# A change to a kernel

A Trainium2 kernel in Tile. Each change is traced through the code before it is run; then its result is given, and at the end why.

## The inputs

From the reference program:

~~~python
D_MODEL = 1024
BATCH = 1
SEQ = 512
DEPTH = 2
CHUNK = 64
N_MEM = 256
D_MIX = D_MODEL
D_A = D_MIX // 2
D_B = D_MIX - D_A
HGRN_KDIM = 128
HGRN_HEADS = D_A // HGRN_KDIM
HGRN_VDIM = D_A // HGRN_HEADS
POOL_WINDOWS = (2, 4, 8, 16)
POOL_GROUPS = len(POOL_WINDOWS)
POOL_CH = D_B // POOL_GROUPS
D_IN = 4 * D_A + D_B
D_FF = ((8 * D_MODEL // 3) + 127) // 128 * 128
XA_HEADS = 4
XA_HEAD_DIM = D_MODEL // XA_HEADS
EPS = 1e-6
kernel_name = 'hymba_hgrn2_pool_macaron_memxattn'
_drawn_inputs = setup_inputs
def setup_inputs(seed: int = 0) -> dict:
    key = jax.random.key(seed)
    ks = jax.random.split(key, 24)
    f32 = jnp.float32
    def nrm(k, shape, scale):
        return jax.random.normal(k, shape, f32) * scale
    def gain(k, shape):
        return 1.0 + 0.1 * jax.random.normal(k, shape, f32)
    L, D, F = DEPTH, D_MODEL, D_FF
    return {
        'x': nrm(ks[0], (BATCH, SEQ, D), 1.0),
        'mem': nrm(ks[1], (BATCH, N_MEM, D), 1.0),
        'ffn1_norm': gain(ks[2], (L, D)),
        'ffn1_w1': nrm(ks[3], (L, D, F), D ** -0.5),
        'ffn1_w3': nrm(ks[4], (L, D, F), D ** -0.5),
        'ffn1_w2': nrm(ks[5], (L, F, D), F ** -0.5),
        'mix_norm': gain(ks[6], (L, D)),
        'w_in': nrm(ks[7], (L, D, D_IN), D ** -0.5),
        'lb_logits': nrm(ks[8], (L, D_A), 1.0),
        'hgrn_norm': gain(ks[9], (L, D_A)),
        'pool_w': nrm(ks[10], (L, POOL_GROUPS, POOL_CH, POOL_CH), POOL_CH ** -0.5),
        'pool_scale': gain(ks[11], (L, D_B)),
        'w_out': nrm(ks[12], (L, D_MIX, D), D_MIX ** -0.5),
        'xa_norm': gain(ks[13], (L, D)),
        'mem_norm': gain(ks[14], (L, D)),
        'xa_wq': nrm(ks[15], (L, D, D), D ** -0.5),
        'xa_wkv': nrm(ks[16], (L, D, 2 * D), D ** -0.5),
        'xa_wo': nrm(ks[17], (L, D, D), D ** -0.5),
        'ffn2_norm': gain(ks[18], (L, D)),
        'ffn2_w1': nrm(ks[19], (L, D, F), D ** -0.5),
        'ffn2_w3': nrm(ks[20], (L, D, F), D ** -0.5),
        'ffn2_w2': nrm(ks[21], (L, F, D), F ** -0.5),
        'final_norm': gain(ks[22], (D,)),
    }
def setup_inputs(seed=0):
    import zlib
    import numpy as np
    out = dict(_drawn_inputs(seed))
    spreads = {}
    factors = {'xa_norm': 4.622, 'mem_norm': 3.164}
    for name, (base, spread) in spreads.items():
        noise = np.random.default_rng([zlib.crc32(name.encode()), seed]).standard_normal(out[name].shape)
        drawn = base * np.exp(spread * noise) if base else spread * noise
        out[name] = __import__('jax').numpy.asarray(drawn.astype(out[name].dtype))
    for name, factor in factors.items():
        out[name] = (out[name] * factor).astype(out[name].dtype)
    return out
~~~

## The kernel

This version passes the check below. Parts that the changes do not touch are left out, as marked.

~~~python
from contextlib import ExitStack
import concourse.bass as bass
import concourse.tile as tile
from concourse import mybir
from concourse.masks import make_identity
from concourse._compat import with_exitstack
F32 = mybir.dt.float32
F32R = mybir.dt.float32r
I32 = mybir.dt.int32
AF = mybir.ActivationFunctionType
ALU = mybir.AluOpType
AX = mybir.AxisListType
P = 128
D = 1024
T = 512
M = 256
L = 2
NK = D // P
NT = T // P
DA = 512
H = 4
FF = 2816
NJ = FF // P
# ... lines 24 to 30 stand in the diff
    nc = tc.nc
    pe, act, dve, pool = nc.tensor, nc.scalar, nc.vector, nc.gpsimd
    const = ctx.enter_context(tc.tile_pool(name="const", bufs=1))
    wp = ctx.enter_context(tc.tile_pool(name="wp", bufs=3))
    hp = ctx.enter_context(tc.tile_pool(name="hp", bufs=16))
    sp = ctx.enter_context(tc.tile_pool(name="sp", bufs=19))
    tp = ctx.enter_context(tc.tile_pool(name="tp", bufs=2))
    sm = ctx.enter_context(tc.tile_pool(name="sm", bufs=3))
    pacc = ctx.enter_context(tc.tile_pool(name="pacc", bufs=4, space=bass.MemoryType.PSUM))
    pp = ctx.enter_context(tc.tile_pool(name="pp", bufs=4, space=bass.MemoryType.PSUM))
    def acc_tile():
# ... lines 42 to 149 stand in the diff
        mss = sm.tile([P, 2], F32, tag="mss", name="mss", bufs=1)
        for i in range(2):
            t = s_tile([P, D], F32, "mraw")
            nc.scalar.dma_start(t, ap["mem"][0, i * P:(i + 1) * P, :])
            junk = s_tile([P, D], F32, "mjunk")
            act.activation(junk, t, AF.Square, accum_out=mss[:, i:i + 1])
            mr.append(t)
        mrs = sm.tile([P, 2], F32, tag="mrs", name="mrs", bufs=1)
        dve.tensor_scalar(mss, mss, 1.0 / D, EPS, op0=ALU.mult, op1=ALU.add)
# ... lines 159 to 164 stand in the diff
                for i in range(2):
# ... lines 166 to 182 stand in the diff
                self.sq = s
            else:
# ... lines 185 to 220 stand in the diff
                for c, e in todo:
                    a = (whl[0][:, e, c * P:(c + 1) * P], whl[1][:, e, c * P:(c + 1) * P])
                    mm3(accs[c], a, parts[g[e]], start=gi == 0 and e == 0, stop=last and e == n - 1)
# ... lines 224 to 279 stand in the diff
        def levels():
            tot = f
            for m in (1, 2, 4, 8, 16, 32, 64, 128, 256):
                nb = T // (2 * m)
                tots = [None, None]
                for g in range(2):
                    if m == 1:
                        for hh in range(2):
                            ps = ps_tile()
                            for i in range(NT):
                                sl = slice(i * P, (i + 1) * P)
                                pe.matmul(ps[:, sl], kg[g][:, hh, sl], q[g][:, hh, sl], start=True, stop=True)
                            dve.tensor_tensor(atd[g][:, hh], ps.rearrange("p (i t) -> p i t", t=P),
                                              ident.rearrange("p (o t) -> p o t", o=1).broadcast_to([P, NT, P]), op=ALU.mult)
                            yield
                    if m <= 32:
                        ps = ps_tile()
                        for hh in range(2):
                            for i in range(NT):
                                sl = slice(i * P, (i + 1) * P)
                                rhs = qf[g][:, hh, sl].rearrange("p (b e j) -> p b e j", e=2, j=m)[:, :, 1, :]
                                o = ps[:, (hh * NT + i) * 64:(hh * NT + i + 1) * 64]
                                pe.matmul(o, kg[g][:, hh, sl], rhs, start=True, stop=True)
                        for hh in range(2):
                            o = atd[g][:, hh].rearrange("p i (b e j) -> p i b e j", e=2, j=m)
                            src = ps[:, hh * 256:(hh + 1) * 256].rearrange("p (i b j) -> p i b j", i=NT, j=m)
# ... lines 306 to 312 stand in the diff
                            for i in range(NT):
                                a = kg[g][:, hh, i * P:i * P + 64]
                                b = qf[g][:, hh, i * P + 64:(i + 1) * P]
# ... lines 316 to 322 stand in the diff
                            off[2 * g + hh] = s_tile([P, 768], F32, "off")
                            for e in range(2):
                                a = kg[g][:, hh, 2 * e * P:(2 * e + 1) * P]
                                b = qf[g][:, hh, (2 * e + 1) * P:(2 * e + 2) * P]
                                pe.matmul(ps[:, (hh * 2 + e) * P:(hh * 2 + e + 1) * P], a, b, start=True, stop=True)
# ... lines 328 to 334 stand in the diff
                            for e in range(2):
# ... lines 336 to 342 stand in the diff
                        qv = qf[g].rearrange("p h (b e j) -> p h b e j", e=2, j=m)
                        for hh in range(2):
                            dve.tensor_tensor(kv[:, hh, :, 0, :], kv[:, hh, :, 0, :],
                                              tv[:, hh, :, 1:2].broadcast_to([P, nb, m]), op=ALU.mult)
                            dve.tensor_tensor(qv[:, hh, :, 1, :], qv[:, hh, :, 1, :],
                                              tv[:, hh, :, 0:1].broadcast_to([P, nb, m]), op=ALU.mult)
# ... lines 349 to 354 stand in the diff
            for _ in range(n):
                next(lev, None)
        step(2)
# ... lines 358 to 364 stand in the diff
            act.activation(t3, t1, AF.Sigmoid)
            pool.tensor_tensor(sg[h // 2][:, h % 2], t1, t3, op=ALU.mult)
# ... lines 367 to 375 stand in the diff
                    sl = slice(i * P, (i + 1) * P)
                    mm3(accs[i], (norm.h[k][0][:, sl], norm.h[k][1][:, sl]), (wh[:, e], wl[:, e]),
                        start=k == 0, stop=k == NK - 1)
            step(2)
# ... lines 380 to 389 stand in the diff
            for t in (u, sa, sb):
                pool.memset(t[:, :16], 0.0)
            dve.tensor_tensor(u[:, 16:], ps, r, op=ALU.mult)
            src, dst, w_ = u, sa, 1
            while w_ < win:
# ... lines 395 to 415 stand in the diff
            col = [0, 384, 640]
            for i in range(NT):
                if i < 3:
# ... lines 419 to 448 stand in the diff
            t = s_tile([P, 2, 2, M], F32R, "mn")
            for e in range(2):
                k = 2 * k2 + e
                split(t[:, 0, e], t[:, 1, e], memT[:, k], scale=vcol("mem_norm", l, k))
                mn.append((t[:, 0, e], t[:, 1, e]))
# ... lines 454 to 468 stand in the diff
        sr = sm.tile([P, NT], F32, tag="sr", name="sr", bufs=2)
        dve.tensor_scalar(sr, norm.col, XSCALE, None, op0=ALU.mult)
        pr = []
        for i in range(NT):
            sl = slice(i * P, (i + 1) * P)
            pi = s_tile([P, XH, M], F32, "p")
            mx = sm.tile([P, XH], F32, tag="mx", name="mx")
            su = sm.tile([P, XH], F32, tag="su", name="su")
            for hp_ in range(2):
                ps = ps_tile()
                for hh in range(2):
                    h = 2 * hp_ + hh
                    for c in range(2):
                        x = qT[2 * h + c]
                        mm3(ps[:, hh * M:(hh + 1) * M], (x[0][:, sl], x[1][:, sl]), kT[2 * h + c], start=c == 0, stop=c == 1)
                dve.reduce_max(mx[:, 2 * hp_:2 * hp_ + 2], ps.rearrange("p (h m) -> p h m", m=M), axis=AX.X)
                nb_ = mx[:, 2 * hp_:2 * hp_ + 2]
                dve.tensor_scalar(nb_, nb_, sr[:, i:i + 1], -1.0, op0=ALU.mult, op1=ALU.mult)
                for hh in range(2):
                    h = 2 * hp_ + hh
                    act.activation(pi[:, h], ps[:, hh * M:(hh + 1) * M], AF.Exp, bias=mx[:, h:h + 1], scale=sr[:, i:i + 1],
                                   accum_out=su[:, h:h + 1])
            dve.reciprocal(su, su)
            for h in range(XH):
                dve.tensor_scalar(pi[:, h], pi[:, h], su[:, h:h + 1], None, op0=ALU.mult)
            pr.append(pi)
# ... lines 495 to 557 stand in the diff
_OUTS = [((1, 512, 1024), 'float32')]
def kernel(**inputs):
    import numpy as _np
    import concourse.bacc as _bacc
    import concourse.tile as _tile
    from concourse import mybir as _mybir
    from concourse.bass_utils import run_bass_kernel_spmd as _run
    nc = _bacc.Bacc("TRN2", target_bir_lowering=False, num_devices=1)
    arrays, args = {}, {}
    for name in _INS:
        a = _np.ascontiguousarray(inputs[name])
        arrays[f"in_{name}_dram"] = a
        args[name] = nc.dram_tensor(f"in_{name}_dram", a.shape, _mybir.dt.from_np(a.dtype), kind="ExternalInput").ap()
    outs = []
    for i, (shape, dtype) in enumerate(_OUTS):
        dt = _mybir.dt.from_np(_np.dtype(dtype))
        outs.append(nc.dram_tensor(f"out_{i}_dram", shape, dt, kind="ExternalOutput").ap())
# ... lines 575 to 578 left out
~~~

## The check

Each version is built for the chip and then run in the instruction-level simulator with its race detector on. The run must end, and the outputs must be finite and agree with the reference within bounds. A version can fail by a data race, a semaphore race, a deadlock, NaN or inf, wrong values, a read of memory that it has not written, or a refusal by the build. The simulator fills memory that was never written with NaN and refuses most reads of bytes that still belong to an earlier tile. Tile gives a tile its slot at its first write; tiles of one tag take their slots in the order in which the code first writes them, while other ready work may be reordered; a deadlock over slots is found when the kernel is built.

## Change 1, to the kernel above

~~~diff
--- before.py
+++ after.py
@@ -24,7 +24,7 @@
 EPS = 1e-6
 XH = 4
 XSCALE = 256.0 ** -0.5
-VECS = [("ffn1_norm", 8), ("mix_norm", 8), ("xa_norm", 8), ("mem_norm", 8), ("ffn2_norm", 8),
+VECS = [("mix_norm", 8), ("xa_norm", 8), ("mem_norm", 8), ("ffn2_norm", 8),
         ("hgrn_norm", 4), ("pool_scale", 4), ("lb_logits", 4)]
 @with_exitstack
 def trunk_kernel(ctx: ExitStack, tc: tile.TileContext, ap: dict, out: bass.AP):
@@ -42,108 +42,164 @@
         return pacc.tile([P, 512], F32, tag="acc", name="acc")
     def ps_tile():
         return pp.tile([P, 512], F32, tag="ps", name="ps")
-    def h_tile(dt=F32R):
-        return hp.tile([P, 512], dt, tag="h", name="h")
+    def h_tile():
+        return hp.tile([P, 512], F32R, tag="h", name="h")
     def s_tile(shape, dt, name):
         return sp.tile(shape, dt, tag="s", name=name)
-    def split(hi, lo, src, scale=None, src2=None):
+    def split(hi, lo, src, scale=None):
         if scale is None:
             act.copy(hi, src)
             dve.tensor_tensor(lo, src, hi.bitcast(F32), op=ALU.subtract)
         else:
             act.activation(hi, src, AF.Copy, scale=scale)
             dve.scalar_tensor_tensor(lo, src, scale, hi.bitcast(F32), op0=ALU.mult, op1=ALU.subtract)
-    def load_w(src, shape):
-        n = 1
-        for s in shape[1:]:
-            n *= s
-        raw = wp.tile([P, 1024], F32, tag="raw", name="raw", bufs=4)
-        hi = wp.tile([P, 1024], F32R, tag="whi", name="whi")
-        lo = wp.tile([P, 1024], F32R, tag="wlo", name="wlo")
-        rv = raw[:, :n]
-        if len(shape) == 3:
-            rv = rv.rearrange("p (a b) -> p a b", b=shape[2])
-        nc.sync.dma_start(rv, src)
-        split(hi[:, :n], lo[:, :n], raw[:, :n])
-        hv, lv = hi[:, :n], lo[:, :n]
-        if len(shape) == 3:
-            hv = hv.rearrange("p (a b) -> p a b", b=shape[2])
-            lv = lv.rearrange("p (a b) -> p a b", b=shape[2])
-        return hv, lv
     def mm3(o, a, b, start, stop):
         pe.matmul(o, a[0], b[0], start=start, stop=False)
         pe.matmul(o, a[0], b[1], start=False, stop=False)
         pe.matmul(o, a[1], b[0], start=False, stop=stop)
+    class Weights:
+        RAW, HL = 4, 3
+        def __init__(self):
+            self.src, self.raw, self.hl, self.at = [], {}, {}, 0
+        def cols(self, w, c):
+            self.src.append((w.rearrange("(k p) f -> p k f", p=P)[:, :, c * P:(c + 1) * P], NK, P))
+        def rows(self, w, k, n, lo, hi):
+            self.src.append((w.rearrange("(k p) d -> p k d", p=P)[:, k:k + n, lo:hi], n, hi - lo))
+        def project(self, w, nk, order=None):
+            for half in range(2):
+                for g in groups(nk, order):
+                    self.rows(w, g[0], len(g), half * 512, (half + 1) * 512)
+        def load(self, i):
+            if i < len(self.src) and i not in self.raw:
+                src, a, b = self.src[i]
+                t = wp.tile([P, 1024], F32, tag="raw", name="raw", bufs=self.RAW)
+                nc.sync.dma_start(t[:, :a * b].rearrange("p (a b) -> p a b", b=b), src)
+                self.raw[i] = t
+        def cut(self, i):
+            if i < len(self.src) and i not in self.hl:
+                self.load(i)
+                _, a, b = self.src[i]
+                hi = wp.tile([P, 1024], F32R, tag="whi", name="whi", bufs=self.HL)
+                lo = wp.tile([P, 1024], F32R, tag="wlo", name="wlo", bufs=self.HL)
+                n = a * b
+                split(hi[:, :n], lo[:, :n], self.raw[i][:, :n])
+                self.hl[i] = tuple(t[:, :n].rearrange("p (a b) -> p a b", b=b) for t in (hi, lo))
+        def next(self):
+            i = self.at
+            self.at += 1
+            for j in range(i, i + self.HL):
+                self.cut(j)
+            for j in range(i, i + self.HL + self.RAW):
+                self.load(j)
+            return self.hl.pop(i)
+    def groups(nk, order=None):
+        order = list(order or range(nk))
+        return [order[i:i + 2] for i in range(0, nk, 2)]
+    wts = Weights()
+    MIX_OUT = [6, 7, 4, 5, 0, 1, 2, 3]
+    POOL_ORDER = [3, 2, 1, 0]
+    for l in range(L):
+        for w1, w3, w2 in (("ffn1_w1", "ffn1_w3", "ffn1_w2"), ("ffn2_w1", "ffn2_w3", "ffn2_w2")):
+            for half in range(2):
+                n = NJ // 2
+                for j in range(half * n, (half + 1) * n):
+                    wts.cols(ap[w1][l], j)
+                    wts.cols(ap[w3][l], j)
+                wts.project(ap[w2][l][half * n * P:(half + 1) * n * P, :], n)
+            if w1 == "ffn1_w1":
+                for c in (4, 5, 6, 7, 0, 1, 2, 3, 12, 13, 14, 15):
+                    wts.cols(ap["w_in"][l], c)
+                for k in range(0, NK, 2):
+                    wts.rows(ap["w_in"][l], k, 2, 2 * DA, 3 * DA)
+                for g in POOL_ORDER:
+                    wts.cols(ap["w_in"][l], 16 + g)
+                wts.project(ap["w_out"][l], NK, MIX_OUT)
+                for c in range(NK):
+                    wts.cols(ap["xa_wkv"][l], c)
+                for c in range(NK):
+                    wts.cols(ap["xa_wq"][l], c)
+                for k in range(NK):
+                    wts.rows(ap["xa_wkv"][l], k, 1, D, 2 * D)
+                wts.project(ap["xa_wo"][l], NK)
+    xT = [const.tile([P, T], F32, name=f"xT{d}") for d in range(NK)]
+    vraw1 = s_tile([16, P], F32, "vraw1")
+    nc.scalar.dma_start(vraw1, ap["ffn1_norm"].rearrange("l (r c) -> (l r) c", c=P))
+    xr = []
+    for c in range(4):
+        t = s_tile([P, NT, 256], F32, "xraw")
+        nc.sync.dma_start(t, ap["x"][0].rearrange("(i p) d -> p i d", p=P)[:, :, c * 256:(c + 1) * 256])
+        xr.append(t)
+        if c == 1:
+            wts.load(0)
+    wts.load(1)
     ident = const.tile([P, P], F32, name="ident")
     make_identity(nc, ident)
     ones = const.tile([P, P], F32, name="ones")
     pool.memset(ones, 1.0)
     nhalf = const.tile([P, 4], F32, name="nhalf")
     pool.memset(nhalf, -0.5)
-    masks = {}
-    for m in (1, 2, 4, 8, 16, 32):
-        nb = 64 // m
-        mk = const.tile([P, 64], F32, name=f"mask{m}")
-        mv = mk.rearrange("p (b i) -> p b i", i=m)
-        pool.memset(mk, 1.0)
-        pool.affine_select(out=mv, in_=mv, compare_op=ALU.is_ge, fill=0.0, base=0,
-                           pattern=[[-2 * m, nb], [0, m]], channel_multiplier=1)
-        pool.affine_select(out=mv, in_=mv, compare_op=ALU.is_ge, fill=0.0, base=m - 1,
-                           pattern=[[2 * m, nb], [0, m]], channel_multiplier=-1)
-        masks[m] = mk.bitcast(I32)
-    cnt = const.tile([P, 16], F32, name="cnt")
-    cnt_i = const.tile([P, 16], I32, name="cnt_i")
-    pool.iota(cnt_i, pattern=[[1, 16]], base=1, channel_multiplier=0)
-    dve.tensor_copy(cnt, cnt_i)
-    dve.reciprocal(cnt, cnt)
-    vraw = sm.tile([P, P], F32, tag="vraw", name="vraw", bufs=1)
-    pool.memset(vraw, 0.0)
+    vec1 = const.tile([P, 16], F32, name="vec1")
+    vps = ps_tile()
+    pe.transpose(vps[:, :16], vraw1, ident[:16, :16])
+    dve.tensor_copy(vec1, vps[:, :16])
+    vec = const.tile([P, P], F32, name="vec")
     vrow = {}
-    at = 0
-    for name, n in VECS:
-        for l in range(L):
-            vrow[name, l] = at
-            at += n
-        nc.scalar.dma_start(vraw[at - L * n:at, :], ap[name].rearrange("l (r c) -> (l r) c", c=P))
-    vrow["final_norm", 0] = at
-    nc.scalar.dma_start(vraw[at:at + 8, :], ap["final_norm"].rearrange("(r c) -> r c", c=P))
-    at += 8
-    vec = const.tile([P, P], F32, name="vec")
-    vps = ps_tile()
-    pe.transpose(vps[:, :P], vraw, ident)
-    dve.tensor_copy(vec, vps[:, :P])
     def vcol(name, l, i):
+        if name == "ffn1_norm":
+            return vec1[:, 8 * l + i:8 * l + i + 1]
         c = vrow[name, l] + i
         return vec[:, c:c + 1]
+    def turn_x(d):
+        ps = ps_tile()
+        for i in range(NT):
+            pe.transpose(ps[:, i * P:(i + 1) * P], xr[d // 2][:, i, (d % 2) * P:(d % 2 + 1) * P], ident)
+        dve.tensor_copy(xT[d], ps)
+    masks = {}
+    cnt = const.tile([P, 16], F32, name="cnt")
     lbt = const.tile([P, L, H], F32, name="lbt")
     olb = const.tile([P, L, H], F32, name="olb")
-    lg = [vec[:, vrow["lb_logits", l]:vrow["lb_logits", l] + H] for l in range(L)]
-    lmx = sm.tile([P, H], F32, tag="lmx", name="lmx", bufs=1)
-    le = sm.tile([P, L, H], F32, tag="le", name="le", bufs=1)
-    lsum = sm.tile([P, H], F32, tag="lsum", name="lsum", bufs=1)
-    dve.tensor_tensor(lmx, lg[0], lg[1], op=ALU.max)
-    for l in range(L):
-        dve.tensor_tensor(le[:, l], lg[l], lmx, op=ALU.subtract)
-    act.activation(le, le, AF.Exp)
-    dve.tensor_tensor(lsum, le[:, 0], le[:, 1], op=ALU.add)
-    dve.reciprocal(lsum, lsum)
-    for l in range(L):
-        dve.tensor_tensor(le[:, l], le[:, l], lsum, op=ALU.mult)
-    dve.tensor_tensor(lbt[:, 0], le[:, 0], le[:, 0], op=ALU.subtract)
-    dve.tensor_tensor(lsum, le[:, 0], le[:, 1], op=ALU.add)
-    dve.tensor_tensor(lbt[:, 1], lsum, le[:, 0], op=ALU.subtract)
-    dve.tensor_scalar(olb, lbt, -1.0, 1.0, op0=ALU.mult, op1=ALU.add)
-    xT = [const.tile([P, T], F32, name=f"xT{d}") for d in range(NK)]
-    xr = []
-    for i in range(NT):
-        t = s_tile([P, D], F32, "xraw")
-        nc.sync.dma_start(t, ap["x"][0, i * P:(i + 1) * P, :])
-        xr.append(t)
-    for d in range(NK):
-        ps = ps_tile()
-        for i in range(NT):
-            pe.transpose(ps[:, i * P:(i + 1) * P], xr[i][:, d * P:(d + 1) * P], ident)
-        dve.tensor_copy(xT[d], ps)
+    def constants():
+        for m in (1, 2, 4, 8, 16, 32):
+            nb = 64 // m
+            mk = const.tile([P, 64], F32, name=f"mask{m}")
+            mv = mk.rearrange("p (b i) -> p b i", i=m)
+            pool.memset(mk, 1.0)
+            pool.affine_select(out=mv, in_=mv, compare_op=ALU.is_ge, fill=0.0, base=0,
+                               pattern=[[-2 * m, nb], [0, m]], channel_multiplier=1)
+            pool.affine_select(out=mv, in_=mv, compare_op=ALU.is_ge, fill=0.0, base=m - 1,
+                               pattern=[[2 * m, nb], [0, m]], channel_multiplier=-1)
+            masks[m] = mk.bitcast(I32)
+        cnt_i = sm.tile([P, 16], I32, tag="cnt_i", name="cnt_i", bufs=1)
+        pool.iota(cnt_i, pattern=[[1, 16]], base=1, channel_multiplier=0)
+        dve.tensor_copy(cnt, cnt_i)
+        dve.reciprocal(cnt, cnt)
+        vraw = s_tile([P, P], F32, "vraw")
+        pool.memset(vraw, 0.0)
+        at = 0
+        for name, n in VECS:
+            for l in range(L):
+                vrow[name, l] = at
+                at += n
+            nc.scalar.dma_start(vraw[at - L * n:at, :], ap[name].rearrange("l (r c) -> (l r) c", c=P))
+        vps = ps_tile()
+        pe.transpose(vps[:, :P], vraw, ident)
+        dve.tensor_copy(vec, vps[:, :P])
+        lg = [vec[:, vrow["lb_logits", l]:vrow["lb_logits", l] + H] for l in range(L)]
+        lmx = sm.tile([P, H], F32, tag="lmx", name="lmx", bufs=1)
+        le = sm.tile([P, L, H], F32, tag="le", name="le", bufs=1)
+        lsum = sm.tile([P, H], F32, tag="lsum", name="lsum", bufs=1)
+        dve.tensor_tensor(lmx, lg[0], lg[1], op=ALU.max)
+        for l in range(L):
+            dve.tensor_tensor(le[:, l], lg[l], lmx, op=ALU.subtract)
+        act.activation(le, le, AF.Exp)
+        dve.tensor_tensor(lsum, le[:, 0], le[:, 1], op=ALU.add)
+        dve.reciprocal(lsum, lsum)
+        for l in range(L):
+            dve.tensor_tensor(le[:, l], le[:, l], lsum, op=ALU.mult)
+        dve.tensor_tensor(lbt[:, 0], le[:, 0], le[:, 0], op=ALU.subtract)
+        dve.tensor_tensor(lsum, le[:, 0], le[:, 1], op=ALU.add)
+        dve.tensor_tensor(lbt[:, 1], lsum, le[:, 0], op=ALU.subtract)
+        dve.tensor_scalar(olb, lbt, -1.0, 1.0, op0=ALU.mult, op1=ALU.add)
     memT = const.tile([P, NK, M], F32, name="memT")
     def prepare_mem():
         mr = []
@@ -159,6 +215,7 @@
         pool.tensor_tensor(mrs, mss, nhalf[:, :2], op=ALU.pow)
         for i in range(2):
             dve.tensor_scalar(mr[i], mr[i], mrs[:, i:i + 1], None, op0=ALU.mult)
+        yield
         for d2 in range(NK // 2):
             ps = ps_tile()
             for e in range(2):
@@ -166,17 +223,38 @@
                     d = 2 * d2 + e
                     pe.transpose(ps[:, e * M + i * P:e * M + (i + 1) * P], mr[i][:, d * P:(d + 1) * P], ident)
             dve.tensor_copy(memT[:, 2 * d2:2 * d2 + 2, :], ps.rearrange("p (a b) -> p a b", b=M))
+            if d2 % 2:
+                yield
+    def col_rsqrt(sq, inv, tag, tile=acc_tile):
+        ps = tile()
+        for i in range(NT):
+            pe.matmul(ps[:, i:i + 1], sq[:, i * P:(i + 1) * P], ones[:, 0:1], start=True, stop=True)
+        v = sm.tile([P, NT], F32, tag="v", name="v")
+        dve.tensor_scalar(v, ps[:, :NT], inv, EPS, op0=ALU.mult, op1=ALU.add)
+        col = sm.tile([P, NT], F32, tag=tag, name=tag)
+        pool.tensor_tensor(col, v, nhalf, op=ALU.pow)
+        return col
+    def diagonals(col):
+        dg = tp.tile([P, NT, P], F32, tag="sqa", name="dg")
+        for i in range(NT):
+            dve.tensor_scalar(dg[:, i], ident, col[:, i:i + 1], None, op0=ALU.mult)
+        return dg
+    def col_to_row(dg, tile=acc_tile):
+        pr = tile()
+        pe.matmul(pr, ones, dg.rearrange("p a b -> p (a b)"), start=True, stop=True)
+        return pr
     class Norm:
-        def __init__(self, gain, l, row=True, parts=True):
-            self.gain, self.l, self.row, self.parts = gain, l, row, parts
+        def __init__(self, gain, l, row=True):
+            self.gain, self.l, self.row = gain, l, row
             self.h = [None] * NK
             self.sq = None
-            self.n = 0
+            self.ticks = 0
+            self.waiting = []
+            self.r = self.col = None
         def add(self, d):
-            if self.parts:
-                hi, lo = h_tile(), h_tile()
-                split(hi, lo, xT[d], scale=vcol(self.gain, self.l, d))
-                self.h[d] = (hi, lo)
+            hi, lo = h_tile(), h_tile()
+            split(hi, lo, xT[d], scale=vcol(self.gain, self.l, d))
+            self.h[d] = (hi, lo)
             s = tp.tile([P, T], F32, tag="sq", name="sq")
             act.activation(s, xT[d], AF.Square)
             if self.sq is None:
@@ -185,36 +263,33 @@
                 a = tp.tile([P, T], F32, tag="sqa", name="sqa")
                 pool.tensor_tensor(a, self.sq, s, op=ALU.add)
                 self.sq = a
-            self.n += 1
-            if self.n == NK:
-                self.finish()
-        def finish(self):
-            ps = ps_tile()
-            for i in range(NT):
-                pe.matmul(ps[:, i:i + 1], self.sq[:, i * P:(i + 1) * P], ones[:, 0:1], start=True, stop=True)
-            v = sm.tile([P, NT], F32, tag="v", name="v")
-            dve.tensor_scalar(v, ps[:, :NT], 1.0 / D, EPS, op0=ALU.mult, op1=ALU.add)
-            self.col = sm.tile([P, NT], F32, tag="rcol", name="rcol")
-            pool.tensor_tensor(self.col, v, nhalf, op=ALU.pow)
-            if self.row:
-                dg = tp.tile([P, NT, P], F32, tag="sqa", name="dg")
-                for i in range(NT):
-                    dve.tensor_scalar(dg[:, i], ident, self.col[:, i:i + 1], None, op0=ALU.mult)
-                pr = ps_tile()
-                pe.matmul(pr, ones, dg.rearrange("p a b -> p (a b)"), start=True, stop=True)
+        def tick(self):
+            self.ticks += 1
+            if self.ticks == 2:
+                self.col = col_rsqrt(self.sq, 1.0 / D, "rcol")
+                if self.row:
+                    self.dg = diagonals(self.col)
+            if self.ticks == 3 and self.row:
+                pr = col_to_row(self.dg)
                 self.r = tp.tile([P, T], F32, tag="rrow", name="rrow")
                 act.copy(self.r, pr)
-    def project(w, nk, parts, f, after, order=None, per=2):
-        order = list(order or range(nk))
-        groups = [order[i:i + per] for i in range(0, nk, per)]
-        wv = w.rearrange("(k p) d -> p k d", p=P)
+                for fn in self.waiting:
+                    fn()
+        def then(self, fn):
+            if self.r is None:
+                self.waiting.append(fn)
+            else:
+                fn()
+    def project(nk, parts, f, after, order=None, tiles=(ps_tile, acc_tile), between=()):
+        gs = groups(nk, order)
+        between = list(between)
+        late = []
         for half in range(2):
-            accs = [acc_tile() for _ in range(4)]
-            for gi, g in enumerate(groups):
-                whl = []
+            accs = [tiles[half]() for _ in range(4)]
+            for gi, g in enumerate(gs):
+                whl = wts.next()
                 n = len(g)
-                whl = load_w(wv[:, g[0]:g[0] + n, half * 512:(half + 1) * 512], [P, n, 512])
-                last = gi == len(groups) - 1
+                last = gi == len(gs) - 1
                 todo = [(c, e) for e in range(n) for c in range(4)]
                 if last:
                     todo = [(c, e) for c in range(4) for e in range(n)]
@@ -224,56 +299,76 @@
                     if last and e == n - 1:
                         d = half * 4 + c
                         dve.scalar_tensor_tensor(xT[d], accs[c], f, xT[d], op0=ALU.mult, op1=ALU.add)
+                        if half:
+                            after(d)
+                        else:
+                            late.append(d)
+                if between:
+                    between.pop(0)()
+                if half:
+                    for d in late[:2]:
                         after(d)
-    def col_chunk(w, c):
-        return load_w(w.rearrange("(k p) f -> p k f", p=P)[:, :, c * P:(c + 1) * P], [P, NK, P])
-    def col_matmul(ps, whl, parts, n=T):
+                    late = late[2:]
+    def col_matmul(ps, parts, n=T, before=None):
+        whl = wts.next()
         for k in range(NK):
+            if before:
+                before(k)
             mm3(ps[:, :n], (whl[0][:, k, :], whl[1][:, k, :]), parts[k], start=k == 0, stop=k == NK - 1)
-    def ffn(l, w1, w3, w2, norm, after):
+    def ffn(norm, after, before=None, between=None):
+        n = NJ // 2
         for half in range(2):
             a = []
-            for jj in range(NJ // 2):
-                j = half * (NJ // 2) + jj
-                c1 = col_chunk(w1[l], j)
+            for jj in range(n):
                 p1 = ps_tile()
-                col_matmul(p1, c1, norm.h)
+                col_matmul(p1, norm.h, before=before if half == 0 and jj == 0 else None)
+                norm.tick()
                 t1 = tp.tile([P, T], F32, tag="t1", name="t1")
-                dve.tensor_tensor(t1, p1, norm.r, op=ALU.mult)
-                act.activation(t1, t1, AF.Silu)
-                c3 = col_chunk(w3[l], j)
+                def left(p1=p1, t1=t1):
+                    dve.tensor_tensor(t1, p1, norm.r, op=ALU.mult)
+                    act.activation(t1, t1, AF.Silu)
+                norm.then(left)
                 p3 = ps_tile()
-                col_matmul(p3, c3, norm.h)
+                col_matmul(p3, norm.h)
+                norm.tick()
                 t3 = tp.tile([P, T], F32, tag="t3", name="t3")
-                dve.tensor_tensor(t3, p3, norm.r, op=ALU.mult)
-                pool.tensor_tensor(t3, t1, t3, op=ALU.mult)
                 ahl = s_tile([P, 2, T], F32R, "ahl")
-                split(ahl[:, 0], ahl[:, 1], t3)
+                def right(p3=p3, t1=t1, t3=t3, ahl=ahl):
+                    dve.tensor_tensor(t3, p3, norm.r, op=ALU.mult)
+                    pool.tensor_tensor(t3, t1, t3, op=ALU.mult)
+                    split(ahl[:, 0], ahl[:, 1], t3)
+                norm.then(right)
                 a.append((ahl[:, 0], ahl[:, 1]))
-            n = NJ // 2
-            project(w2[l][half * n * P:(half + 1) * n * P, :], n, a, 0.5,
-                    after if half else (lambda d: None))
+                if between:
+                    next(between, None)
+            if half and after is None:
+                return a
+            project(n, a, 0.5, after if half else (lambda d: None))
     def mix(l, norm, after):
-        w = ap["w_in"][l]
-        r = norm.r
         f = [s_tile([P, 2, T], F32, "f") for _ in range(2)]
         kg = [s_tile([P, 2, T], F32, "kg") for _ in range(2)]
         q = [s_tile([P, 2, T], F32, "q") for _ in range(2)]
         qf = [s_tile([P, 2, T], F32, "qf") for _ in range(2)]
         atd = [s_tile([P, 2, NT, P], F32, "atd") for _ in range(2)]
+        pw = s_tile([P, 4, P], F32, "pw")
+        nc.sync.dma_start(pw, ap["pool_w"][l].rearrange("g c d -> c g d"))
         for h in range(H):
             ps = ps_tile()
-            col_matmul(ps, col_chunk(w, 4 + h), norm.h)
-            z = tp.tile([P, T], F32, tag="t1", name="z")
-            sn = tp.tile([P, T], F32, tag="t3", name="sn")
-            dve.tensor_tensor(z, ps, r, op=ALU.mult)
-            act.activation(sn, z, AF.Sigmoid, scale=-1.0)
-            act.activation(z, z, AF.Sigmoid)
-            dve.tensor_scalar(f[h // 2][:, h % 2], z, olb[:, l, h:h + 1], lbt[:, l, h:h + 1], op0=ALU.mult, op1=ALU.add)
-            dve.tensor_scalar(kg[h // 2][:, h % 2], sn, olb[:, l, h:h + 1], None, op0=ALU.mult)
+            col_matmul(ps, norm.h)
+            norm.tick()
+            def forget(h=h, ps=ps):
+                z = tp.tile([P, T], F32, tag="t1", name="z")
+                sn = tp.tile([P, T], F32, tag="t3", name="sn")
+                dve.tensor_tensor(z, ps, norm.r, op=ALU.mult)
+                act.activation(sn, z, AF.Sigmoid, scale=-1.0)
+                act.activation(z, z, AF.Sigmoid)
+                dve.tensor_scalar(f[h // 2][:, h % 2], z, olb[:, l, h:h + 1], lbt[:, l, h:h + 1], op0=ALU.mult, op1=ALU.add)
+                dve.tensor_scalar(kg[h // 2][:, h % 2], sn, olb[:, l, h:h + 1], None, op0=ALU.mult)
+            norm.then(forget)
+        r = norm.r
         for h in range(H):
             ps = ps_tile()
-            col_matmul(ps, col_chunk(w, h), norm.h)
+            col_matmul(ps, norm.h)
             dve.tensor_tensor(q[h // 2][:, h % 2], ps, r, op=ALU.mult)
             pool.tensor_tensor(qf[h // 2][:, h % 2], q[h // 2][:, h % 2], f[h // 2][:, h % 2], op=ALU.mult)
         off = [None] * H
@@ -306,7 +401,6 @@
                             mk = masks[m].rearrange("p (b j) -> p b j", j=m)
                             for i in range(NT):
                                 dve.copy_predicated(o[:, i, :, 1, :], mk, src[:, i])
-                        yield
                     elif m == 64:
                         ps = ps_tile()
                         for hh in range(2):
@@ -316,7 +410,6 @@
                                 pe.matmul(ps[0:64, (hh * NT + i) * 64:(hh * NT + i + 1) * 64], a, b, start=True, stop=True)
                         dve.tensor_copy(atd[g][0:64, :, :, 64:128].rearrange("p h i t -> p (h i) t"),
                                         ps[0:64, :].rearrange("p (x t) -> p x t", t=64))
-                        yield
                     elif m == 128:
                         ps = ps_tile()
                         for hh in range(2):
@@ -328,7 +421,6 @@
                         for hh in range(2):
                             act.copy(off[2 * g + hh][:, 0:128], ps[:, hh * 256:hh * 256 + 128])
                             act.copy(off[2 * g + hh][:, 640:768], ps[:, hh * 256 + 128:hh * 256 + 256])
-                        yield
                     else:
                         for hh in range(2):
                             ps = ps_tile()
@@ -336,7 +428,6 @@
                                 pe.matmul(ps[:, e * 256:(e + 1) * 256], kg[g][:, hh, e * P:(e + 1) * P],
                                           qf[g][:, hh, 256:512], start=True, stop=True)
                             act.copy(off[2 * g + hh][:, 128:640], ps)
-                        yield
                     if m < 256:
                         tv = tot[g].rearrange("p h (b e) -> p h b e", e=2)
                         kv = kg[g].rearrange("p h (b e j) -> p h b e j", e=2, j=m)
@@ -349,6 +440,7 @@
                         nt_ = s_tile([P, 2, nb], F32, "tot") if m == 1 else sm.tile([P, 2, nb], F32, tag=f"tot{m}", name="tot", bufs=2)
                         dve.tensor_tensor(nt_, tv[:, :, :, 0], tv[:, :, :, 1], op=ALU.mult)
                         tots[g] = nt_
+                    yield
                 tot = tots
         lev = levels()
         def step(n=1):
@@ -358,7 +450,7 @@
         sg = [s_tile([P, 2, T], F32, "sg") for _ in range(2)]
         for h in range(H):
             ps = ps_tile()
-            col_matmul(ps, col_chunk(w, 12 + h), norm.h)
+            col_matmul(ps, norm.h)
             t1 = tp.tile([P, T], F32, tag="t1", name="gz")
             t3 = tp.tile([P, T], F32, tag="t3", name="gs")
             dve.tensor_tensor(t1, ps, r, op=ALU.mult)
@@ -367,9 +459,8 @@
             step(2)
         v = [s_tile([P, 2, DA], F32, "v") for _ in range(2)]
         accs = [acc_tile() for _ in range(NT)]
-        wv = w.rearrange("(k p) f -> p k f", p=P)
         for k2 in range(NK // 2):
-            wh, wl = load_w(wv[:, 2 * k2:2 * k2 + 2, 2 * DA:3 * DA], [P, 2, DA])
+            wh, wl = wts.next()
             for e in range(2):
                 k = 2 * k2 + e
                 for i in range(NT):
@@ -380,10 +471,11 @@
         for i in range(NT):
             dve.tensor_scalar(v[i // 2][:, i % 2], accs[i], norm.col[:, i:i + 1], None, op0=ALU.mult)
         parts = [None] * NK
-        for g in range(4):
+        pts = {}
+        for g in POOL_ORDER:
             win = 2 ** (g + 1)
             ps = ps_tile()
-            col_matmul(ps, col_chunk(w, 16 + g), norm.h)
+            col_matmul(ps, norm.h)
             u = tp.tile([P, 16 + T], F32, tag="u", name="u", bufs=1)
             sa = tp.tile([P, 16 + T], F32, tag="sa", name="sa", bufs=1)
             sb = tp.tile([P, 16 + T], F32, tag="sb", name="sb", bufs=1)
@@ -395,21 +487,22 @@
                 pool.tensor_tensor(dst[:, 16:], src[:, 16:], src[:, 16 - w_:16 + T - w_], op=ALU.add)
                 src, dst = dst, (sb if dst is sa else sa)
                 w_ *= 2
-            pt = tp.tile([P, T], F32, tag="t1", name="pt")
+            pt = tp.tile([P, T], F32, tag="t1" if g % 2 else "t3", name="pt")
             dve.scalar_tensor_tensor(pt, src[:, 16:], 1.0 / win, u[:, 16:], op0=ALU.mult, op1=ALU.subtract)
             dve.tensor_tensor(pt[:, :win], src[:, 16:16 + win], cnt[:, :win], op=ALU.mult)
             dve.tensor_tensor(pt[:, :win], pt[:, :win], u[:, 16:16 + win], op=ALU.subtract)
-            pw = sm.tile([P, P], F32, tag="pw", name="pw", bufs=2)
-            nc.sync.dma_start(pw, ap["pool_w"][l, g])
-            ps2 = ps_tile()
-            pe.matmul(ps2, pw, pt, start=True, stop=True)
-            hi, lo = h_tile(), h_tile()
-            split(hi, lo, ps2, scale=vcol("pool_scale", l, g))
-            parts[4 + g] = (hi, lo)
-            step(2)
+            pts[g] = pt
+            step(1)
         for _ in lev:
             pass
-        for h in range(H):
+        def pooled(g):
+            ps = ps_tile()
+            pe.matmul(ps, pw[:, g], pts[g], start=True, stop=True)
+            hi, lo = h_tile(), h_tile()
+            split(hi, lo, ps, scale=vcol("pool_scale", l, g))
+            parts[4 + g] = (hi, lo)
+        o, sq, dg = [None] * H, [None] * H, [None] * H
+        def read(h):
             ps = ps_tile()
             d0 = atd[h // 2][:, h % 2]
             vs = [v[i // 2][:, i % 2, h * P:(h + 1) * P] for i in range(NT)]
@@ -419,30 +512,22 @@
                     n = (3 - i) * P
                     pe.matmul(ps[:, (i + 1) * P:], vs[i], off[h][:, col[i]:col[i] + n], start=i == 0, stop=False)
                 pe.matmul(ps[:, i * P:(i + 1) * P], vs[i], d0[:, i], start=False, stop=i == NT - 1)
-            sq = tp.tile([P, T], F32, tag="sq", name="osq")
-            act.activation(sq, ps, AF.Square)
-            o = tp.tile([P, T], F32, tag="t1", name="o")
-            dve.scalar_tensor_tensor(o, ps, vcol("hgrn_norm", l, h), sg[h // 2][:, h % 2], op0=ALU.mult, op1=ALU.mult)
-            ro = row_rsqrt(sq, 1.0 / P)
-            dve.tensor_tensor(o, o, ro, op=ALU.mult)
+            sq[h] = tp.tile([P, T], F32, tag="sq", name="osq")
+            act.activation(sq[h], ps, AF.Square)
+            o[h] = tp.tile([P, T], F32, tag="t1" if h % 2 else "t3", name="o")
+            dve.scalar_tensor_tensor(o[h], ps, vcol("hgrn_norm", l, h), sg[h // 2][:, h % 2], op0=ALU.mult, op1=ALU.mult)
+        def scale(h):
+            dg[h] = diagonals(col_rsqrt(sq[h], 1.0 / P, "ocol", ps_tile))
+        def emit(h):
+            pr = col_to_row(dg[h], ps_tile)
+            dve.tensor_tensor(o[h], o[h], pr, op=ALU.mult)
             hi, lo = h_tile(), h_tile()
-            split(hi, lo, o)
+            split(hi, lo, o[h])
             parts[h] = (hi, lo)
-        project(ap["w_out"][l], NK, parts, 1.0, after, order=[4, 5, 6, 7, 0, 1, 2, 3])
-    def row_rsqrt(sq, inv):
-        ps = ps_tile()
-        for i in range(NT):
-            pe.matmul(ps[:, i:i + 1], sq[:, i * P:(i + 1) * P], ones[:, 0:1], start=True, stop=True)
-        v = sm.tile([P, NT], F32, tag="v", name="v")
-        dve.tensor_scalar(v, ps[:, :NT], inv, EPS, op0=ALU.mult, op1=ALU.add)
-        col = sm.tile([P, NT], F32, tag="ocol", name="ocol")
-        pool.tensor_tensor(col, v, nhalf, op=ALU.pow)
-        dg = tp.tile([P, NT, P], F32, tag="sqa", name="dg")
-        for i in range(NT):
-            dve.tensor_scalar(dg[:, i], ident, col[:, i:i + 1], None, op0=ALU.mult)
-        pr = ps_tile()
-        pe.matmul(pr, ones, dg.rearrange("p a b -> p (a b)"), start=True, stop=True)
-        return pr
+        pooled(3), pooled(2), read(0), pooled(1), read(1), scale(0), pooled(0), read(2), scale(1), emit(0)
+        read(3), scale(2), emit(1)
+        project(NK, parts, 1.0, after, order=MIX_OUT, tiles=(acc_tile, acc_tile),
+                between=[lambda: (scale(3), emit(2)), lambda: emit(3)])
     def xattn(l, norm, after):
         mn = []
         for k2 in range(NK // 2):
@@ -454,15 +539,17 @@
         kT = []
         for c in range(NK):
             ps = ps_tile()
-            col_matmul(ps, col_chunk(ap["xa_wkv"][l], c), mn, n=M)
+            col_matmul(ps, mn, n=M)
             if c % 2 == 0:
                 t = s_tile([P, 2, 2, M], F32R, "kT")
             split(t[:, 0, c % 2], t[:, 1, c % 2], ps[:, :M])
             kT.append((t[:, 0, c % 2], t[:, 1, c % 2]))
+            if c % 3 == 2:
+                norm.tick()
         qT = []
         for c in range(NK):
             ps = ps_tile()
-            col_matmul(ps, col_chunk(ap["xa_wq"][l], c), norm.h)
+            col_matmul(ps, norm.h)
             t = s_tile([P, 2, T], F32R, "qT")
             split(t[:, 0], t[:, 1], ps)
             qT.append((t[:, 0], t[:, 1]))
@@ -495,63 +582,109 @@
         v = [(s_tile([P, D], F32R, "vh"), s_tile([P, D], F32R, "vl")) for _ in range(2)]
         accs = [acc_tile() for _ in range(4)]
         for k in range(NK):
-            wh, wl = load_w(ap["xa_wkv"][l][k * P:(k + 1) * P, D:2 * D], [P, D])
-            for i in range(2):
-                sl = slice(i * P, (i + 1) * P)
-                for hf in range(2):
-                    cs = slice(hf * 512, (hf + 1) * 512)
-                    mm3(accs[2 * i + hf], (mn[k][0][:, sl], mn[k][1][:, sl]), (wh[:, cs], wl[:, cs]), start=k == 0, stop=k == NK - 1)
-        for i in range(2):
+            wh, wl = wts.next()
+            last = k == NK - 1
             for hf in range(2):
                 cs = slice(hf * 512, (hf + 1) * 512)
-                split(v[i][0][:, cs], v[i][1][:, cs], accs[2 * i + hf])
+                for i in range(2):
+                    sl = slice(i * P, (i + 1) * P)
+                    mm3(accs[2 * hf + i], (mn[k][0][:, sl], mn[k][1][:, sl]), (wh[:, 0, cs], wl[:, 0, cs]),
+                        start=k == 0, stop=last)
+                    if last:
+                        split(v[i][0][:, cs], v[i][1][:, cs], accs[2 * hf + i])
         parts = []
-        for h in range(XH):
-            pT = []
+        pT = {}
+        def turn(h):
+            pT[h] = []
             for mc in range(2):
                 ps = ps_tile()
                 for i in range(NT):
                     pe.transpose(ps[:, i * P:(i + 1) * P], pr[i][:, h, mc * P:(mc + 1) * P], ident)
                 t = s_tile([P, 2, T], F32R, "pT")
                 split(t[:, 0], t[:, 1], ps)
-                pT.append((t[:, 0], t[:, 1]))
+                pT[h].append((t[:, 0], t[:, 1]))
+        def read(h):
             for dc in range(2):
-                ps = ps_tile()
+                ps = acc_tile()
                 cs = slice(h * 256 + dc * P, h * 256 + (dc + 1) * P)
                 for mc in range(2):
-                    mm3(ps, (v[mc][0][:, cs], v[mc][1][:, cs]), pT[mc], start=mc == 0, stop=mc == 1)
+                    mm3(ps, (v[mc][0][:, cs], v[mc][1][:, cs]), pT[h][mc], start=mc == 0, stop=mc == 1)
                 hi, lo = h_tile(), h_tile()
                 split(hi, lo, ps)
                 parts.append((hi, lo))
-        project(ap["xa_wo"][l], NK, parts, 1.0, after)
+        turn(0), turn(1), read(0), turn(2), read(1), turn(3), read(2), read(3)
+        project(NK, parts, 1.0, after)
+    def finish(a):
+        n = len(a)
+        gain = s_tile([P, D], F32, "gain")
+        nc.scalar.dma_start(gain, ap["final_norm"].rearrange("(o d) -> o d", o=1).broadcast_to([P, D]))
+        y = [s_tile([P, D], F32, "y") for _ in range(NT)]
+        ss = sm.tile([P, NT, 2], F32, tag="fss", name="fss", bufs=1)
+        for i in range(NT):
+            for hf in range(2):
+                ps = ps_tile()
+                for c in range(4):
+                    pe.transpose(ps[:, c * P:(c + 1) * P], xT[hf * 4 + c][:, i * P:(i + 1) * P], ident)
+                act.copy(y[i][:, hf * 512:(hf + 1) * 512], ps)
+        gs = groups(n)
+        tiles = (acc_tile, ps_tile)
+        for half in range(2):
+            cs = slice(half * 512, (half + 1) * 512)
+            accs = [tiles[half]() for _ in range(NT)]
+            for gi, g in enumerate(gs):
+                whl = wts.next()
+                last = gi == len(gs) - 1
+                todo = [(i, e) for e in range(len(g)) for i in range(NT)]
+                if last:
+                    todo = [(i, e) for i in range(NT) for e in range(len(g))]
+                for i, e in todo:
+                    sl = slice(i * P, (i + 1) * P)
+                    x = a[g[e]]
+                    mm3(accs[i], (x[0][:, sl], x[1][:, sl]), (whl[0][:, e], whl[1][:, e]),
+                        start=gi == 0 and e == 0, stop=last and e == len(g) - 1)
+                    if last and e == len(g) - 1:
+                        yi = y[i][:, cs]
+                        dve.scalar_tensor_tensor(yi, accs[i], 0.5, yi, op0=ALU.mult, op1=ALU.add)
+                        sq = tp.tile([P, 512], F32, tag="sq", name="fsq")
+                        act.activation(sq, yi, AF.Square, accum_out=ss[:, i, half:half + 1])
+                        (dve if half else pool).tensor_tensor(yi, yi, gain[:, cs], op=ALU.mult)
+                        if half:
+                            v = sm.tile([P, 1], F32, tag="fv", name="fv")
+                            dve.tensor_tensor(v, ss[:, i, 0:1], ss[:, i, 1:2], op=ALU.add)
+                            dve.tensor_scalar(v, v, 1.0 / D, EPS, op0=ALU.mult, op1=ALU.add)
+                            col = sm.tile([P, 1], F32, tag="fcol", name="fcol")
+                            pool.tensor_tensor(col, v, nhalf[:, 0:1], op=ALU.pow)
+                            act.activation(y[i][:, :512], y[i][:, :512], AF.Copy, scale=col)
+                            dve.tensor_scalar(yi, yi, col, None, op0=ALU.mult)
+                            nc.sync.dma_start(out[0, sl, :], y[i])
     norm = Norm("ffn1_norm", 0)
-    for d in range(NK):
-        norm.add(d)
-    prepare_mem()
+    def enter(k):
+        for d in {0: (0, 1, 2, 3), 2: (4, 5), 4: (6, 7)}.get(k, ()):
+            turn_x(d)
+            norm.add(d)
+    def early():
+        yield
+        yield
+        constants()
+        yield
+        yield from prepare_mem()
     for l in range(L):
         nxt = Norm("mix_norm", l)
-        ffn(l, ap["ffn1_w1"], ap["ffn1_w3"], ap["ffn1_w2"], norm, nxt.add)
+        if l == 0:
+            ffn(norm, nxt.add, before=enter, between=early())
+        else:
+            ffn(norm, nxt.add)
         norm, nxt = nxt, Norm("xa_norm", l, row=False)
         mix(l, norm, nxt.add)
         norm, nxt = nxt, Norm("ffn2_norm", l)
         xattn(l, norm, nxt.add)
         norm = nxt
-        nxt = Norm("ffn1_norm", l + 1) if l + 1 < L else Norm("final_norm", 0, row=False, parts=False)
-        ffn(l, ap["ffn2_w1"], ap["ffn2_w3"], ap["ffn2_w2"], norm, nxt.add)
-        norm = nxt
-    xg = []
-    for d in range(NK):
-        t = h_tile(F32)
-        dve.tensor_scalar(t, xT[d], vcol("final_norm", 0, d), None, op0=ALU.mult)
-        xg.append(t)
-    for i in range(NT):
-        o = s_tile([P, D], F32, "o")
-        for hf in range(2):
-            ps = ps_tile()
-            for c in range(4):
-                pe.transpose(ps[:, c * P:(c + 1) * P], xg[hf * 4 + c][:, i * P:(i + 1) * P], ident)
-            dve.tensor_scalar(o[:, hf * 512:(hf + 1) * 512], ps, norm.col[:, i:i + 1], None, op0=ALU.mult)
-        nc.sync.dma_start(out[0, i * P:(i + 1) * P, :], o)
+        if l + 1 < L:
+            nxt = Norm("ffn1_norm", l + 1)
+            ffn(norm, nxt.add)
+            norm = nxt
+        else:
+            finish(ffn(norm, None))
 _INS = ['x', 'mem', 'ffn1_norm', 'ffn1_w1', 'ffn1_w3', 'ffn1_w2', 'mix_norm', 'w_in', 'lb_logits', 'hgrn_norm', 'pool_w',
         'pool_scale', 'w_out', 'xa_norm', 'mem_norm', 'xa_wq', 'xa_wkv', 'xa_wo', 'ffn2_norm', 'ffn2_w1', 'ffn2_w3',
         'ffn2_w2', 'final_norm']
~~~

### Trace

1. The diff in order.
   - `VECS` loses `ffn1_norm`.
   - `h_tile` and `split` are narrowed, and `load_w` gives way to `Weights` (tags raw/whi/wlo).
   - Setup is reordered around `vraw1`, `vec1` and `turn_x`; `constants()` is deferred and `prepare_mem` becomes a generator.
   - `Norm` gets `tick` and `then`. `project` takes its PSUM tags as an argument and has `late` and `between`.
   - `ffn` defers its closures. `mix` gets `pw` in tag s, one common yield per level and `g`, and a staggered tail (t1, t3, sq, sqa).
   - `xattn` ticks and reorders v and the pT reads.
   - `finish` computes the last projection with tokens on partitions.

2. Does the weight list match the consumers? Per layer it holds ffn1, mix, xattn, ffn2. ffn pushes w1 j, w3 j, and consumes p1, p3. With n=11 there are 6 groups, the last of length 1, on both sides. Mix pushes columns 4..7, 0..3, 12..15, then four row pairs, then 16+g for g=3,2,1,0; the code computes forget, q, gate, v and pool in that order. MIX_OUT groups are [6,7],[4,5],[0,1],[2,3], each contiguous, so `k:k+n` with `g[0]` is right. Xattn pushes 8 key columns, 8 wq, 8 value rows and wo, matching its order. The value entry has shape [P,1,1024] and is read as `wh[:, 0, cs]`. The sequences agree.

3. Can the prefetch hold too many slots? `next()` at i=0 cuts 0,1,2 (3 whi, 3 wlo) and loads through 6. Raws 0..2 have their splits written, so raws 3..6 fill 4 buffers. At i=1, cut(3) takes the slot freed by entry 0's matmuls, already in the code. At the end `i < len(self.src)` stops both. No cycle.

4. Setup: who writes before reads? `vraw1` is 16 rows by DMA; the transpose uses `ident[:16, :16]` and fills `vec1` columns 0..15, read as 8*l+i. `enter(0)` turns and adds d=0..3, `enter(2)` 4,5 and `enter(4)` 6,7, each before `mm3` reads `parts[k]`, which is the live list `norm.h`. p1 keeps one ps bank and the transposes use others. `early()` runs constants at jj=2 and memory work at jj=3,4,5, all within half 0. `vcol("mix_norm")` first occurs in half 1's project, after `vec` is filled with 88 rows over a full memset. Outside `constants()`, masks, cnt, lbt and memT are read only in mix or xattn.

5. Deferred norm. ffn: after p1 tick 1; after p3 tick 2 forms col and dg; after the next p1 tick 3 sets `self.r` before the waiting closures. Live ps tiles are then p1, p3, p1', which is 3 of 4; the norm uses acc. Mix: forget h=0,1 wait, the third tick releases them, and `r = norm.r` is read after four ticks. Xattn ticks at c=2 and c=5, so `norm.col` exists before `sr`; its row is off. All eight adds precede the ticks because `late` has 4 entries and is emptied after groups 0 and 1, with at least 4 groups.

6. PSUM in project. Default: half 0 takes 4 ps, half 1 takes 4 acc. In mix both take acc while scale(3), emit(2), emit(3) use ps. Every accumulator has its own bank, so a `start` in one does not clear another's written bits, which the Trainium skill's PSUM page confines to the bank and quadrants written. Xattn reads use acc after v's accumulators are split. Two readers or writers of one bank are ordered by Tile.

7. Tag h, 16 slots. In the mix project 16 parts are live. In half 1 group 0 frees 4, add(0), add(1) take 4; group 1 frees 4 for add(2), add(3). In the last group add(4), add(5) take group 2's four. Does add(6) deadlock, placed before c=3's matmuls that still read the last parts? Those matmuls are on PE, write an accumulator already placed, and need nothing from add(6). PE advances and releases the slots. This closes.

8. Mix tail, two slots per tag. t1 holds pts3, pts1; t3 holds pts2, pts0. pooled(3), pooled(2) free one each; read(0) takes t3; pooled(1), then read(1) takes t1; pooled(0) precedes read(2) on t3; read(3) takes pts1's t1. Tag sq: reads 0,1 fill it, scale(0) frees one before read(2), scale(1) before read(3). Tag sqa: dg0, dg1, emit(0), dg2, emit(1), dg3, emit(2). Never three. parts[2] and parts[3] are set after groups 0 and 1, before group 3 reads them.

9. Tag s, 19 slots, with `pw` now held long. Start of mix: f, kg, q, qf, atd make 10, pw 11, tot at m=1 two more 13, sg 15. f and q fall free after m=1, tot after m=2. With v and four off the late peak is kg2+qf2+atd2+pw+off4+sg2+v2 = 15. The `pw` DMA precedes later loads on sync, but the previous project's loads come before it and 11 ahl tiles leave room. Xattn: mn4+kT4+qT8 = 16, p0..p2 make 19; p3 is first written after the i=3 matmuls of heads 0,1, the last readers of qT 0..3. It closes, and v and pT come after.

10. Levels: the yield now follows the kg/qf scaling. There are 6+16 = 22 yields against 2+8+8+4 = 22 steps, and `for _ in lev` drains the rest. Each m still reads state updated by the previous m.

11. `finish`. Half 0 of ffn2 is already in xT through project; half 1 returns `a`. y is the transposed xT; acc gives [token, 512] from lhsT = ahl slice and rhs = weights. y += 0.5*acc, squares go to `ss[:, i, half]`, then the gain multiply, then col on both halves before the DMA. Half 0's sum is written before half 1 adds it. Slots: 11 ahl + gain + 4 y = 16. acc holds half 0, ps half 1 after the y transposes. The pool operands `yi` and `gain` are SBUF; `col` is [P,1]. The algebra equals y*gain*rsqrt(mean+EPS).

12. Space: s, h, wp and tp buffer counts are unchanged; vraw (512 B) and the two sm pw buffers leave, while vec1, fss, fv, fcol are small. No growth.

13. Forecast: no step found a fault. The riskiest access is the h-slot take by add(6) inside the last group, closed by PE's independent c=3 matmuls; next is the tag rotation in the mix tail, closed by the order `pooled(3), pooled(2), read(0), pooled(1), read(1), scale(0)`. Some doubt remains over scheduler slot placement. The version is expected to pass.

Verdict before the run: it passes the check (chance of passing: 86 in 100).

### Result

The version passed the check.

## Why change 1 passed

A near version deadlocked:

~~~text
DeadlockException: Deadlock detected!
Tile sb_11387 (needed by I-11390, InstMemset from kernel.py::483) is waiting for a slot of tag 'sb' (without tag= or offset=, a tile's tag is its name) of pool 'tp' (bufs=1); all of that tag's slots are held by sb_11324.
Tile sa_11386 (needed by I-11389, InstMemset from kernel.py::483) is waiting for a slot of tag 'sa' (without tag= or offset=, a tile's tag is its name) of pool 'tp' (bufs=1); all of that tag's slots are held by sa_11323.
Tile u_11385 (needed by I-11388, InstMemset from kernel.py::483) is waiting for a slot of tag 'u' (without tag= or offset=, a tile's tag is its name) of pool 'tp' (bufs=1); all of that tag's slots are held by u_11322.
[cut]
~~~

From that version to this one:

~~~diff
--- before.py
+++ after.py
@@ -226,6 +226,6 @@
             if d2 % 2:
                 yield
-    def col_rsqrt(sq, inv, tag):
-        ps = acc_tile()
+    def col_rsqrt(sq, inv, tag, tile=acc_tile):
+        ps = tile()
         for i in range(NT):
             pe.matmul(ps[:, i:i + 1], sq[:, i * P:(i + 1) * P], ones[:, 0:1], start=True, stop=True)
@@ -240,6 +240,6 @@
             dve.tensor_scalar(dg[:, i], ident, col[:, i:i + 1], None, op0=ALU.mult)
         return dg
-    def col_to_row(dg):
-        pr = acc_tile()
+    def col_to_row(dg, tile=acc_tile):
+        pr = tile()
         pe.matmul(pr, ones, dg.rearrange("p a b -> p (a b)"), start=True, stop=True)
         return pr
@@ -518,7 +518,7 @@
             dve.scalar_tensor_tensor(o[h], ps, vcol("hgrn_norm", l, h), sg[h // 2][:, h % 2], op0=ALU.mult, op1=ALU.mult)
         def scale(h):
-            dg[h] = diagonals(col_rsqrt(sq[h], 1.0 / P, "ocol"))
+            dg[h] = diagonals(col_rsqrt(sq[h], 1.0 / P, "ocol", ps_tile))
         def emit(h):
-            pr = col_to_row(dg[h])
+            pr = col_to_row(dg[h], ps_tile)
             dve.tensor_tensor(o[h], o[h], pr, op=ALU.mult)
             hi, lo = h_tile(), h_tile()
@@ -527,5 +527,5 @@
         pooled(3), pooled(2), read(0), pooled(1), read(1), scale(0), pooled(0), read(2), scale(1), emit(0)
         read(3), scale(2), emit(1)
-        project(NK, parts, 1.0, after, order=MIX_OUT, tiles=(acc_tile, ps_tile),
+        project(NK, parts, 1.0, after, order=MIX_OUT, tiles=(acc_tile, acc_tile),
                 between=[lambda: (scale(3), emit(2)), lambda: emit(3)])
     def xattn(l, norm, after):
~~~

The tightest place is the `w_out` projection in `mix`. Its first half holds four accumulators in tag acc, which has `bufs=4`. They are released only as the last group, `[2, 3]`, finishes them one by one, and that group reads `parts[2]` and `parts[3]`, written by `emit(2)` and `emit(3)` through `between`.

In the near version `col_rsqrt` and `col_to_row` called `acc_tile()`. `scale(3)` therefore asked for a fifth acc slot during half 0. No accumulator could be freed before the last group, the last group needed `emit(3)`, and `emit(3)` needed acc. That is a cycle.

Here `"ocol", ps_tile` and `col_to_row(dg[h], ps_tile)` put those temporaries in tag ps, whose four slots the projection leaves alone. This holds because the halves now use `tiles=(acc_tile, acc_tile)`. Half 1 merely waits for half 0's `xT` updates, which need nothing from half 1.

The printed part of the message names only `u`, `sa` and `sb`, waiting in I-11388, I-11389 and I-11390. Those memsets have no data input, so they likely ran ahead and are bystanders. The acc wait is not printed, and which layer they belong to is not shown. The rule, a slot wait closing a cycle, comes from the message; the slot counts come from the code.

On a chip. No chip run of this version is shown, and a pass in the simulator leaves that open.

The trace in hindsight. The forecast was right. Step 6 is the deciding one: it states that "both take acc while scale(3), emit(2), emit(3) use ps". It then closes on written bits and bank ordering, and does not follow the slot cycle that this split avoids, so the main risk is covered by the right fact but not by the full argument. Step 13 ranks `add(6)` and the tag rotation above it.

One sentence of step 6 is too wide: "Two readers or writers of one bank are ordered by Tile" holds for two different engines, while two TensorE accesses to one bank get queue order only. Nothing in this change turns on that. Recounted: 22 yields against 22 steps, 88 vector rows, a late peak of 15 in tag s, 16 slots in `finish`. The pass settles the doubt over slot placement in steps 7, 8 and 9.

To carry over. When work that produces an operand is interleaved into an accumulation loop, check that its temporary PSUM tiles do not share a full tag with accumulators that can be released only after that operand is consumed.
